# A change to a kernel

A Trainium2 kernel in raw Bass. Each change is traced through the code before it is run; then its result is given, and at the end why.

## The inputs

From the reference program:

~~~python
D_MODEL = 1024
BATCH = 1
SEQ = 512
DEPTH = 1
GRID_W = 64
CTX_LEN = 256
MIX_WIDTH = D_MODEL
POOL_WIDTH = MIX_WIDTH // 2
N_POOL_GROUPS = 4
POOL_GROUP_DIM = POOL_WIDTH // N_POOL_GROUPS
POOL_WINDOWS = (2, 4, 8, 16)
ATTN_WIDTH = MIX_WIDTH - POOL_WIDTH
N_HEADS = 8
HEAD_DIM = ATTN_WIDTH // N_HEADS
NA_KH = 8
NA_KW = 16
NA_QB = 16
NA_KB = 32
NA_NCB = GRID_W // NA_QB
D_FF = 4 * D_MODEL
N_MOD = 6
EPS = 1e-6
N_MEM = 256
MLA_HEADS = 4
QK_NOPE = 128
QK_ROPE = 64
QK_HEAD = QK_NOPE + QK_ROPE
V_HEAD = 128
Q_LORA = 384
KV_LORA = 256
ROPE_THETA = 10000.0
Q_BLOCK = 128
HG_HEADS = 4
HG_DK = 128
HG_DV = 128
HG_CHUNK = 64
MEM_HEADS = 4
MEM_HEAD_DIM = 128
MLA_WIDTH = MLA_HEADS * V_HEAD
HG_KWIDTH = HG_HEADS * HG_DK
HG_WIDTH = HG_HEADS * HG_DV
MEM_WIDTH = MEM_HEADS * MEM_HEAD_DIM
MIX_WIDTH_2 = MLA_WIDTH + HG_WIDTH + MEM_WIDTH
D_FF_2 = -(-8 * D_MODEL // (3 * 256)) * 256
IN_WIDTH = Q_LORA + KV_LORA + QK_ROPE + 2 * HG_KWIDTH + 2 * HG_WIDTH + MEM_WIDTH
def setup_inputs(seed=0):
    out = dict(first_inputs(seed))
    for name, value in second_inputs(seed + 1).items():
        if name != "x":
            out[name + "_2"] = value
    return out
def setup_inputs(seed=0):
    import zlib
    import numpy as np
    out = dict(_drawn_inputs(seed))
    spreads = {}
    factors = {'rpb': 8.0,
     'q_a_norm_2': 3.98,
     'mla_q_norm_2': 4.108,
     'mla_k_norm_2': 4.073,
     'hg_lb_logits_2': 8.0,
     'hg_out_norm_2': 4.307,
     'mem_q_norm_2': 3.57,
     'mla_out_norm_2': 3.622,
     'mem_out_norm_2': 3.83,
     'norm_ffn_2': 2.766}
    for name, (base, spread) in spreads.items():
        noise = np.random.default_rng([zlib.crc32(name.encode()), seed]).standard_normal(out[name].shape)
        drawn = base * np.exp(spread * noise) if base else spread * noise
        out[name] = __import__('jax').numpy.asarray(drawn.astype(out[name].dtype))
    for name, factor in factors.items():
        out[name] = (out[name] * factor).astype(out[name].dtype)
    return out
~~~

## The kernel

This version passes the check below. Parts that the changes do not touch are left out, as marked.

~~~python
import itertools
from collections import Counter, namedtuple
import numpy as np
import concourse.bass as bass
from concourse import mybir
F32 = mybir.dt.float32
F32R = mybir.dt.float32r
U8 = mybir.dt.uint8
I32 = mybir.dt.int32
ALU = mybir.AluOpType
ACT = mybir.ActivationFunctionType
AX = mybir.AxisListType.X
# ... lines 13 to 18 left out
BESIDE = (22, 23, 24, 25, 0, 1, 2, 3, 4, 5, 18, 19, 20, 21)
VEC = {}
def _vec_layout():
    at = 0
# ... lines 23 to 36 left out
    def tile(name, m, ks, raw=False):
        plan.extend((name, k, m, raw) for k in ks)
# ... lines 39 to 58 left out
    for half in range(2):
# ... lines 60 to 68 left out
        tile("w_in_2", m, range(8))
    wide("w_in_2", 14, range(8))
    for m in BESIDE:
        tile("w_in_2", m, range(8))
# ... lines 73 to 82 left out
    for half in range(2):
# ... lines 84 to 97 left out
    lo, hi = WIDE.get(name, (0, 0))
    return lo <= m < hi
def _tables():
    place, split, count, final, key = {}, {}, [], {}, {}
    times = Counter(b[:3] for b in PLAN if b)
    for at, b in enumerate(PLAN):
# ... lines 104 to 113 left out
    for at, b in enumerate(PLAN):
# ... lines 115 to 141 left out
        self.engine, self.met = engine, {}
    def wait_ge(self, sem, value):
        if value > self.met.get(sem.name, 0):
            self.engine.wait_ge(sem, value)
            self.met[sem.name] = value
SIGNALS = (
# ... lines 148 to 151 left out
    "summed root "
    "ones sel silu_c mod_mm mod_row mod_col mod_ab coef_a mod_acc mod_sum mod_late coef_b coef_c "
    "sq add_v add_g hi mult full rest_v rest_g lo "
    "x_scaled "
    "u pad q k v_a v_v pooled pool_mm pool_y bias "
    "scores biased top expd recip scaled turned turned_sb weighed attended "
    "mix y y_sq m_sq k_mem v_mem post sq_sum "
# ... lines 159 to 166 stand in the diff
def before(**stages):
    n = [0, *itertools.accumulate(stages.values())]
    return namedtuple("Before", stages)(*n[:-1])
SQ = before(x=8, c=8, xt=8, f=9, h3=8, lat=5, om=4, x2=12)
ADD_V = before(x=4, c=7, m=7, xt=1, h3=1, x2=1)
ADD_G = before(y=7, f=6, lat=3, om=3, x2=3)
SQ_SUM = before(xt=2, h3=2, x2=2)
HI = before(first=16, mix=8, hm=8, h2=8, b=32, h3=16, lat=5, ml=4, h4=8, fb=22)
MULT = before(hc=8, h2=8)
FULL = before(first=16, hm=8, h2=8)
REST = before(first=8, hm=4, h2=8)
LO = before(b=32, h3=16, lat=5, ml=4, h4=8, fb=22)
# ... lines 179 to 186 stand in the diff
def logged(name):
    return 2 * ROOTS.index(name) + 1
def summed(name):
    return SUMMED.index(name) + 1
# ... lines 191 to 193 left out
NEAR, MEM0, LAT0, MEM1, LAT1 = 16, 32, 48, 16, 32
# ... lines 195 to 208 left out
def _banks():
# ... lines 210 to 222 left out
    for half in range(2):
# ... lines 224 to 236 left out
    for half in range(2):
        for m in range(11):
            turn(("w_gate_2", 11 * half + m), ("w_up_2", 11 * half + m))
# ... lines 240 to 245 stand in the diff
    bias_in = (s.bias0_in, s.bias1_in)
    row_in = [(s.rows0, s.rows1, s.rows2, s.rows3)[i] for i in ROW_SIGNAL]
    K = 1024
    base = 16512
    def at(name, offset, shape, dt=F32):
        return nc.alloc_sbuf_tensor_at(name, shape, dt, offset=base + offset)
# ... lines 252 to 257 left out
    tm = [at("tmp", (88 + 2 * i) * K, [128, 512]) for i in range(4)]
    rs = [at("rs", (96 + 2 * i) * K, [128, 512]) for i in range(2)]
    acc = [at("acc", (100 + 2 * i) * K, [128, 512]) for i in range(2)]
# ... lines 261 to 263 left out
    ones = at("ones", t0 + 5312, [128, 128])
    mod = at("mod", t0 + 5824, [128, 48, 2])
    coef = at("coef", t0 + 6208, [128, 5, 8])
    lb = at("lb", t0 + 6368, [128, 4, 4])
    eps = at("eps", t0 + 6432, [128, 1])
    small = [at("small", t0 + 6464 + 32 * i, [128, 8]) for i in range(6)]
    R = t0 + 6656
# ... lines 271 to 310 left out
    Z = R + 30 * K
# ... lines 312 to 315 left out
    qM = at("qM", Z + 33 * K, [128, 4, 512])
# ... lines 317 to 319 left out
    gg = at("gg", Z, [128, 4, 512])
    P2 = [at("P", Z + (53 + i) * K, [128, 256]) for i in range(3)]
    PT2 = [at("PTs", Z + (56 + i) * K, [128, 256]) for i in range(2)]
    c32 = [at("c", R + (14 + 2 * i if i < 4 else 10) * K, [128, 512]) for i in range(5)]
    cH = [at("cH", Z + (8 + 2 * i if i < 4 else 41) * K, [128, 512], F32R) for i in range(5)]
    cL = [at("cL", Z + (24 + 2 * i if i < 4 else 43) * K, [128, 512], F32R) for i in range(5)]
    kg = at("kg", R + 12 * K, [128, 512])
# ... lines 327 to 333 stand in the diff
    vl = at("vl", Z + 24 * K, [128, 4, 512])
    col = at("col", Z + 32 * K, [128, 4])
    P3 = [at("P", Z + (33 + 2 * i) * K, [128, 512]) for i in range(3)]
    PT3 = [at("PTs", Z + (20 + 2 * i) * K, [128, 512]) for i in range(2)]
    mlH = at("mlH", R, [128, 4, 512], F32R)
    mlL = at("mlL", Z + 53 * K, [128, 4, 512], F32R)
# ... lines 340 to 344 left out
    banks = nc.alloc_psum_tensor("bank", [128, 8, 512], F32)
    bank = [banks[:, i, :] for i in range(8)]
    STAT = bank[7]
    def vc(name, j=0):
        p = VEC[name][0] + j
        return vecs[:, p:p + 1]
    def vcs(name):
        p, n = VEC[name]
# ... lines 353 to 358 stand in the diff
    def run(ap, m, second):
        return view(ap, m * second, [[2 * m, 512 // (2 * m)], [1, m]])
    def queries(ap, m, chunk, chunks=4):
        return view(ap, m, [[chunk, chunks], [2 * m, 64 // m], [1, m]])
# ... lines 363 to 369 left out
    def logs_f(which, n):
        return lf[:, which + 2, :] if n else bank[2 * which]
# ... lines 372 to 379 stand in the diff
        return i // 4 % 2
    def tensor_program():
        pe = Queue(nc.tensor)
        matmul, transpose = nc.tensor.matmul, nc.tensor.transpose
        freed = [None] * 8
        def claim(b):
            if freed[b]:
                pe.wait_ge(*freed[b])
            return bank[b]
# ... lines 389 to 398 left out
        def tile(name, m, ks, outs, part=None, beside=None):
            for n, k in enumerate(ks):
                if part is not None and n not in part:
                    continue
                w_h, w_l, raise_ = weights(name, k, m)
                for o, x in outs:
                    x_h, x_l, sem, value = x(k)
                    pe.wait_ge(sem, value)
                    mm = products(o, w_h, w_l, x_h, x_l, n == 0, n == len(ks) - 1)
                if raise_:
                    mm.then_inc(s.product, 1)
                if beside is not None:
                    beside(k)
# ... lines 412 to 423 left out
        def rows(name, m0, ks, tokens, outs, beside=None):
# ... lines 425 to 436 left out
        def statistic(name, parts, n=512):
            o = claim(7)
            for i, (sq, lo, hi) in enumerate(parts):
                mm = matmul(o[:, 0:n], ones[lo:hi, :], sq, start=i == 0, stop=i == len(parts) - 1)
            mm.then_inc(s.summed, 1)
            freed[7] = s.root, logged(name)
# ... lines 443 to 486 left out
        def late_column(sec, j, at_=0):
# ... lines 488 to 501 left out
        freed[7] = s.root, logged("x")
# ... lines 503 to 508 left out
        freed[6] = s.mod_row, 4
# ... lines 510 to 550 left out
        def value_rows_of_first():
            outs = [claim(i) for i in range(6)]
# ... lines 553 to 555 left out
        def near_scores(i):
            p, nb = divmod(i, 4)
# ... lines 558 to 560 left out
            outs = [claim(b), claim(b + 1)]
# ... lines 562 to 576 left out
        def near_values(i):
            p, nb = divmod(i, 4)
# ... lines 579 to 642 left out
        freed[7] = s.post, 16
        outs = [claim(BANK["mem_v", i]) for i in range(2)]
# ... lines 645 to 651 left out
        freed[6] = s.add_v, ADD_V.xt + 1
        freed[7] = s.mult, MULT.h2 + 8
# ... lines 654 to 659 left out
        for half in range(2):
# ... lines 661 to 702 left out
        def X3(k):
# ... lines 704 to 710 left out
        freed[7] = s.post2, 16
        freed[1] = s.post2, 8
# ... lines 713 to 720 left out
        freed[1] = s.add_v, ADD_V.h3 + 1
# ... lines 722 to 727 left out
            tile("w_in_2", 6 + h, range(8), [(claim(b), X3)])
# ... lines 729 to 737 left out
        def recurrence(which):
            ee, aa = EE[which], AA[which]
            for n, h in enumerate((which, which + 2)):
# ... lines 741 to 798 left out
                if which:
                    yield
# ... lines 801 to 809 stand in the diff
            return cH[3 + k][:, :], cL[3 + k][:, :], s.lo, LO.lat + k + 4
        def swap_halves(n, dst, sem, value):
            b = BANK["rope", n]
            o = claim(b)
# ... lines 814 to 828 stand in the diff
                w_h, w_l, raise_ = weights("w_ukv_2", k, 4, 4)
                x_h, x_l, sem, value = CK(k)
                pe.wait_ge(sem, value)
                for i, o in enumerate(outs):
                    t = slice(256 * n + 128 * i, 256 * n + 128 * i + 128)
                    mm = products(o, x_h[:, t], x_l[:, t], w_h, w_l, k == 0, k == 1)
            if n == 0:
                mm.then_inc(s.vl_mm, 1)
            else:
                mm.then_inc(s.product, 1)
            for i in range(2):
                freed[BANK["vl", 2 * n + i]] = (s.vl_a if i else s.vl_v), n + 1
        def MM(k):
            if k < 4:
                return mlH[:, k, :], mlL[:, k, :], s.lo, LO.ml + k + 1
            j = k - 4
# ... lines 845 to 859 stand in the diff
                if d == 25:
                    pe.wait_ge(s.add_g, ADD_G.lat + 3)
                    statistic("lk", [(acc[1][:, :], 0, 128)])
                if d == 27:
                    swap_halves(2, kg[:, :], s.kg_g, 1)
            elif d < 30:
                j = d - 28
                if j == 0:
                    o = claim(7)
                    pe.wait_ge(s.root, rooted("lk"))
# ... lines 870 to 872 left out
                    mm.then_inc(s.col, 1)
# ... lines 874 to 888 left out
            elif d < 56:
                i = PART[d]
                if d == 44:
                    pe.wait_ge(s.add_g, ADD_G.om + 3)
                    statistic("om", [(acc[0][:, :], 0, 128)])
                b = BANK["part", i]
                lo = 4 if i < 8 else 8
# ... lines 896 to 909 stand in the diff
                turn(memory, i - 2)
            if 0 <= i - 3 < memory.n:
                h, nb = divmod(i - 3, 4)
                if nb == 0:
                    claim(3)
                pe.wait_ge(s.v_mem, 2)
                weigh(memory, i - 3, bank[3][:, 128 * nb:128 * nb + 128],
                      [vM[:, n, 128 * h:128 * h + 128] for n in range(2)])
                if nb == 3:
                    freed[3] = s.attended, 4 + h + 1
        def latent_item(i):
# ... lines 921 to 927 stand in the diff
            if 0 <= i - 2 < latent.n:
                turn(latent, i - 2)
            if 0 <= i - 3 < latent.n:
                h, nb = divmod(i - 3, 4)
                b = latent.o(i - 3)
                if nb == 0:
                    claim(b)
                pe.wait_ge(s.vl_a, 2)
                pe.wait_ge(s.vl_v, 2)
# ... lines 937 to 968 left out
        for half in range(2):
# ... lines 970 to 985 left out
    def scalar_program():
# ... lines 987 to 1004 left out
        def copy(dst, src, sem, scale=None):
            if scale is None:
                activation(dst, src, ACT.Copy).then_inc(sem, 1)
            else:
                activation(dst, src, ACT.Copy, scale=scale).then_inc(sem, 1)
        def root(name, features, dst, n=512, at_=0):
            act.wait_ge(s.summed, summed(name))
            activation(dst[:, 0:n], STAT[:, at_:at_ + n], ACT.Ln, bias=eps[:, 0:1], scale=1.0 / features).then_inc(s.root, 1)
            act.wait_ge(s.root, logged(name))
            activation(dst[:, 0:n], dst[:, 0:n], ACT.Exp, scale=-0.5).then_inc(s.root, 1)
        def square(dst, src, sem):
            activation(dst, src, ACT.Square).then_inc(sem, 1)
# ... lines 1017 to 1024 stand in the diff
            act.wait_ge(s.turned, g + 1)
            act.wait_ge(s.weighed, max(a.base, g - 1))
            copy(a.PT[i % 2][:, 0:w], bank[a.pt(i)][:, 0:w], s.turned_sb)
# ... lines 1028 to 1030 left out
        for j in range(8):
            act.wait_ge(s.xq1_in if j >= 4 else s.xq0_in, 16)
            square(xsq[:, j, :], xq[:, j, :], s.sq)
            if j == 3:
                act.wait_ge(s.ones, 3)
# ... lines 1036 to 1040 left out
        def first_norm(j):
            act.wait_ge(s.coef_a, j // 2 + 1)
            act.wait_ge(s.x_scaled, j + 1)
            activation(hH[:, j, :], xq[:, j, :], ACT.Identity, bias=mod[:, j, 0:1],
                       scale=coef[:, 0, j:j + 1]).then_inc(s.hi, 1)
        def context_high(j):
            act.wait_ge(s.mult, MULT.hc + j + 1)
            activation(hcH[:, j, :], tm[j % 2][:, 0:256], ACT.Identity, bias=mod[:, j, 1:2],
                       scale=coef[:, 1, j:j + 1]).then_inc(s.hi, 1)
# ... lines 1050 to 1101 left out
        def near_exponent(i):
            sm = small[i % 6]
# ... lines 1104 to 1113 left out
        def near_out(i):
            p, nb = divmod(i, 4)
# ... lines 1116 to 1187 left out
        for j in range(8):
            act.wait_ge(s.mult, MULT.h2 + j + 1)
            activation(hH[:, j, :], bank[2 + j % 2], ACT.Identity, bias=mod[:, 24 + j, 0:1],
                       scale=coef[:, 3, j:j + 1]).then_inc(s.hi, 1)
# ... lines 1192 to 1209 left out
        for half in range(2):
# ... lines 1211 to 1321 left out
        for which in range(2):
# ... lines 1323 to 1327 left out
        def recurrence(which):
            ee, px = EE[which], PX[which]
            for n, h in enumerate((which, which + 2)):
# ... lines 1331 to 1348 left out
                activation(lb[:, which, :], view(px[:, 1, :], 127, [[128, 4]]), ACT.Exp).then_inc(r_ex[which], 1)
                act.wait_ge(r_mm[which], mm0 + 8)
                for c in range(3):
                    d = slice(128 * c, 128 * c + 128)
                    activation(ek[:, d], px[:, 0, d], ACT.Exp, bias=px[:, 1, 128 * c + 127:128 * c + 128],
                               scale=-1.0).then_inc(r_ex[which], 1)
# ... lines 1355 to 1367 left out
                if n:
                    act.wait_ge(s.summed, summed(f"hg{which}"))
                square(tm[which][:, :], bank[b], r_a[which])
                yield
                if which:
# ... lines 1373 to 1389 stand in the diff
        def latent_high(m):
# ... lines 1391 to 1400 stand in the diff
            act.wait_ge(s.qp_sq, j + 1)
            copy(qp[:, j, :], qp[:, j, :], s.qp_g, vc("mla_q_r"))
        def gated_high(j):
            act.wait_ge(s.gg_n, j + 1)
            copy(hH[:, j, :], gg[:, j, :], s.mix2_hi)
        def dense(d):
# ... lines 1407 to 1415 left out
                ahead("w_out_2", 7, 0)
            elif d == 41:
# ... lines 1418 to 1431 stand in the diff
                act.wait_ge(s.kg, 1)
                square(krs[:, :], kg[:, :], s.k_sq)
                act.wait_ge(s.k_sq, 1)
                copy(kg[:, :], kg[:, :], s.kg_g, vc("mla_k_r"))
# ... lines 1436 to 1446 left out
            if d == 29:
                for h in range(4):
                    act.wait_ge(s.gg, h + 1)
                    activation(gg[:, h, :], gg[:, h, :], ACT.Silu).then_inc(s.gg_silu, 1)
                nc.scalar.preload_act_table_set("natural_log_exp_and_others")
            if d in (30, 31):
                query_rope(d - 30)
# ... lines 1454 to 1463 stand in the diff
                    act.wait_ge(s.col_sb, 1)
                else:
                    act.wait_ge(s.product, done("w_ukv_2", 1, 7))
                i = 1 if d == 39 else 3
                copy(vl[:, i, :], bank[BANK["vl", i]], s.vl_a, col[:, i:i + 1])
            if d == 44:
                act.wait_ge(s.add_g, ADD_G.om + 3)
                root("om", 512, tm[0])
        def memory_out(i):
            h, nb = divmod(i, 4)
            if nb < 3:
                return
            act.wait_ge(s.weighed, MEM0 + i + 1)
            copy(oM[:, h, :], bank[3], s.attended)
            act.wait_ge(s.attended, 4 + h + 1)
            if h == 0:
                act.wait_ge(s.summed, summed("lq"))
                square(acc[0][:, :], oM[:, 0, :], s.sq)
            else:
                if h == 1:
                    act.wait_ge(s.summed, summed("hg2"))
                else:
                    act.wait_ge(s.add_g, ADD_G.om + h - 1)
                square(tm[0][:, :], oM[:, h, :], s.sq)
        def latent_out(i):
            h, nb = divmod(i, 4)
            if nb < 3:
                return
            o = bank[latent.o(i)]
            act.wait_ge(s.weighed, LAT0 + i + 1)
            copy(mlH[:, h, :], o, s.hi, vc("mla_out_norm_2", h))
            if h == 0:
                act.wait_ge(s.summed, summed("om"))
                square(acc[0][:, :], o, s.sq)
# ... lines 1498 to 1504 stand in the diff
                held[t] = s.add_g, ADD_G.x2 + h
        def attend(a, i, out_):
# ... lines 1507 to 1513 left out
        for step in STEPS:
# ... lines 1515 to 1525 left out
            if step.latent in (3, 4):
                for j in (2 * step.latent - 6, 2 * step.latent - 5):
                    act.wait_ge(s.om_n, j + 1)
# ... lines 1529 to 1554 left out
        for half in range(2):
# ... lines 1556 to 1572 left out
    def vector_program():
        dve = Queue(nc.vector)
        tt, ts, stt = nc.vector.tensor_tensor, nc.vector.tensor_scalar, nc.vector.scalar_tensor_tensor
# ... lines 1576 to 1578 left out
        def late_rows(n):
            nonlocal late_n
            for _ in range(n):
# ... lines 1582 to 1590 left out
                else:
                    dve.wait_ge(s.mod_acc, late_n)
                    stt(out=sums, in0=w, scalar=ck, in1=sums, op0=ALU.mult, op1=ALU.add).then_inc(s.mod_acc, 1)
                late_n += 1
        def late_vector(sec, at_=0, last=None):
# ... lines 1596 to 1598 left out
        def top(a, i):
            nc.vector.tensor_reduce(small[i % 6][:, 0:1], bank[a.sc(i)][:, 0:a.w(i)], AX, ALU.max, negate=True).then_inc(
                s.biased, 1)
        def normalize(a, i):
            g, w, sm = a.base + i, a.w(i), small[i % 6]
            dve.wait_ge(s.expd, g + 1)
            nc.vector.reciprocal(sm[:, 2:3], sm[:, 1:2]).then_inc(s.recip, 1)
            dve.wait_ge(s.recip, a.one + i + 1)
            ts(a.P[i % 3][:, 0:w], a.P[i % 3][:, 0:w], sm[:, 2:3], None, ALU.mult).then_inc(s.scaled, 1)
        nc.vector.memset(ones[:, :], 1.0).then_inc(s.ones, 1)
        nc.vector.memset(eps[:, :], EPS).then_inc(s.ones, 1)
        nc.vector.memset(cond[:, :, :], 0.0).then_inc(s.ones, 1)
        for j in range(0, 8, 2):
            dve.wait_ge(s.sq, SQ.x + j + 2)
            tt(xsq[:, j, :], xsq[:, j, :], xsq[:, j + 1, :], ALU.add).then_inc(s.add_v, 1)
        dve.wait_ge(s.ident_in, 16)
        for i in range(2):
            tt(sel[:, i, :], ident[:, 64 * i:64 * i + 2], ident[:, 64 * i + 32:64 * i + 34], ALU.add).then_inc(s.sel, 1)
# ... lines 1617 to 1622 stand in the diff
            nc.vector.tensor_copy(mrow[quarter % 2][:, :], bank[6]).then_inc(s.mod_row, 1)
        def first_coefficients(quarter):
            f0 = 2 * quarter
            dve.wait_ge(s.mod_col, quarter + 1)
            tt(view(mod[:, f0, :], 0, [[16, 2], [2, 2], [1, 2]]),
               STAT[:, 0:8].rearrange("p (s j c) -> p s j c", j=2, c=2),
               view(vcs("b_mod"), f0, [[8, 2], [1, 2], [0, 2]]), ALU.add).then_inc(s.mod_ab, 1)
            dve.wait_ge(s.mod_ab, quarter + 1)
            stt(out=view(coef[:, 0, f0:f0 + 2], 0, [[8, 2], [1, 2]]),
                in0=view(mod[:, 8 + f0, :], 0, [[1, 2], [2, 2]]), scalar=1.0,
                in1=view(vcs("g_pre_mix"), f0, [[0, 2], [1, 2]]), op0=ALU.add, op1=ALU.mult).then_inc(s.coef_a, 1)
        def scaled(j):
            tt(xq[:, j, :], xq[:, j, :], rs[0][:, :], ALU.mult).then_inc(s.x_scaled, 1)
        def first_norm(quarter):
# ... lines 1637 to 1639 left out
            for i in range(2):
                j = 2 * quarter + i
                dve.wait_ge(s.rest_g if i else s.rest_v, REST.first + n)
                ts(tm[i][:, :], xq[:, j, :], coef[:, 0, j:j + 1], mod[:, j, 0:1], ALU.mult, ALU.add).then_inc(s.full, 1)
# ... lines 1644 to 1717 left out
        def near_top(i):
            p, nb = divmod(i, 4)
# ... lines 1720 to 1725 left out
        def near_normalize(i):
            sm = small[i % 6]
# ... lines 1728 to 1772 left out
        stt(out=coef[:, 3, :], in0=mod[:, 32:40, 0], scalar=1.0, in1=vcs("g_pre_mlp"), op0=ALU.add,
            op1=ALU.mult).then_inc(s.coef_b, 1)
# ... lines 1775 to 1834 left out
        for half in range(2):
            for m in range(16 * half, 16 * half + 16):
                b = bank[BANK["w_mlp_in", m]]
                dve.wait_ge(s.relu, m + 1)
                stt(out=b, in0=b, scalar=0.0, in1=tm[m % 3][:, :], op0=ALU.max, op1=ALU.mult).then_inc(s.relu_sq, 1)
# ... lines 1840 to 1846 left out
            if half:
# ... lines 1848 to 1850 left out
                tt(lb[:, 1, :], l0, lb[:, 0, :], ALU.subtract).then_inc(s.lb_v, 1)
                tt(lb[:, 2, :], l1, lb[:, 0, :], ALU.subtract).then_inc(s.lb_v, 1)
# ... lines 1853 to 1859 left out
                ts(lb[:, 2, :], lb[:, 3, :], -1.0, 1.0, ALU.mult, ALU.add).then_inc(s.lb_v, 1)
                dve.wait_ge(s.mod_late, 4)
                tt(coef[:, 4, :], mod[:, 40:48, 0], vcs("g_post_mlp"), ALU.mult).then_inc(s.coef_c, 1)
            for m in range(8):
# ... lines 1864 to 1869 stand in the diff
                    dve.wait_ge(s.product, done("w_mlp_out", 31, m))
                    dve.wait_ge(s.y_half, m + 1)
# ... lines 1872 to 1880 left out
        def second_norm(i):
            t = slice(256 * i, 256 * i + 256)
            root_ = STAT[:, t] if i else bank[1][:, t]
            dve.wait_ge(s.root, rooted(("post_a", "post_b")[i]))
            for n in range(9):
                if n < 8:
                    b = bank[(0, 5)[n % 2]][:, 0:256]
                    if 8 * i + n >= 2:
                        dve.wait_ge(s.lo, LO.h3 + 8 * i + n - 1)
# ... lines 1890 to 1942 left out
        def recurrence(which):
            ee, aa, px, states = EE[which], AA[which], PX[which], tm[which]
            for n, h in enumerate((which, which + 2)):
# ... lines 1946 to 1981 left out
                second = view(px[:, :, :], 64, [[128, 4], [512, 2], [1, 64]])
# ... lines 1983 to 1997 left out
                if n:
                    dve.wait_ge(s.summed, summed(f"hg{which}"))
# ... lines 2000 to 2014 left out
                dve.wait_ge(s.root, rooted(f"hg{h}"))
                dve.wait_ge(r_a[which], a0 + 2)
# ... lines 2017 to 2027 stand in the diff
                        (kg[:, :], s.kg) if t == 9 else (gg[:, t - 10, :], s.gg))
            dve.wait_ge(s.product, done("w_in_2", 7, m))
            tt(dst, bank[BANK["w_in_2", m]], rsx[:, :], ALU.mult).then_inc(sem, 1)
        def latent_low(m):
            dve.wait_ge(s.hi, HI.lat + m + 1)
            dve.wait_ge(s.lat, m + 1)
            g = vc("q_a_norm_2", m) if m < 3 else vc("kv_a_norm_2", m - 3)
            stt(out=cL[m][:, :], in0=c32[m][:, :], scalar=g, in1=cH[m][:, :].bitcast(F32), op0=ALU.mult,
                op1=ALU.subtract).then_inc(s.lo, 1)
        def gated(h):
            dve.wait_ge(s.gg_silu, h + 1)
            dve.wait_ge(r_v[h % 2], 5 * (h // 2) + 5)
            tt(gg[:, h, :], gg[:, h, :], lf[:, h, :], ALU.mult).then_inc(s.gg_n, 1)
        def rope(n, dst):
            b, t, r_ = bank[BANK["rope", n]], tm[1][:, :], (n + 1) % 3
            dve.wait_ge(s.rope_mm, r_ + 1)
            dve.wait_ge(s.trig, 2)
            dve.wait_ge(s.summed, summed("hg3"))
            dve.wait_ge(s.rope, 3 * r_)
            tt(t, b, sinT[:, :], ALU.mult).then_inc(s.rope, 1)
# ... lines 2048 to 2075 stand in the diff
            if d == 26:
                latent_low(2)
            if d == 27:
                latent_low(3)
                latent_low(4)
            if d == 28:
                rope(2, kg[:, :])
                dve.wait_ge(s.col, 1)
                nc.vector.tensor_copy(col[:, :], STAT[:, 0:4]).then_inc(s.col_sb, 1)
            if d in (29, 30):
                j = d - 29
                dve.wait_ge(s.product, done("w_uq_2", 2, 4 + j))
                dve.wait_ge(s.root, rooted("lq"))
                tt(qp[:, j, :], bank[BANK["w_uq_2", 4 + j]], rs[1][:, :], ALU.mult).then_inc(s.qp, 1)
            if 31 <= d < 35:
                h = d - 31
                dve.wait_ge(s.product, done("w_uq_2", 2, h))
                tt(qn[:, h, :], bank[BANK["w_uq_2", h]], rs[1][:, :], ALU.mult).then_inc(s.qn, 1)
# ... lines 2094 to 2096 left out
            if d in (32, 33):
                rope(d - 32, qp[:, d - 32, :])
            if 35 <= d < 39:
                h = d - 35
                dve.wait_ge(s.product, done("w_ukv_2", 1, h))
# ... lines 2102 to 2110 stand in the diff
                    dve.wait_ge(s.vl_mm, 1)
                    dve.wait_ge(s.col_sb, 1)
                else:
                    dve.wait_ge(s.product, done("w_ukv_2", 1, 7))
                ts(vl[:, i, :], bank[BANK["vl", i]], col[:, i:i + 1], None, ALU.mult).then_inc(s.vl_v, 1)
            if d - 1 in PART:
                i = PART[d - 1]
                m = i % 8
# ... lines 2119 to 2134 stand in the diff
                dve.wait_ge(s.scores, g + 1)
                tt(o, o, cs[:, O_CAUSAL:O_CAUSAL + 128], ALU.add).then_inc(s.biased, 1)
# ... lines 2137 to 2151 stand in the diff
                    dve.wait_ge(s.attended, 4 + j + 1)
                    stt(out=oM[:, j, :], in0=oM[:, j, :], scalar=vc("mem_out_norm_2", j), in1=tm[0][:, :], op0=ALU.mult,
                        op1=ALU.mult).then_inc(s.om_n, 1)
        for which in range(2):
# ... lines 2156 to 2174 left out
        dve.wait_ge(s.root, rooted("ol"))
# ... lines 2176 to 2193 left out
        for half in range(2):
# ... lines 2195 to 2211 left out
    def gpsimd_program():
        pool = Queue(nc.gpsimd)
        tt = nc.gpsimd.tensor_tensor
# ... lines 2215 to 2260 left out
        def bias(h):
# ... lines 2262 to 2307 left out
        for half in range(2):
# ... lines 2309 to 2358 left out
        def dense(d):
# ... lines 2360 to 2373 left out
            if d in (13, 15, 19):
                pool.wait_ge(s.sq, SQ.lat + (2, 3, 5)[(13, 15, 19).index(d)])
                if d == 15:
                    pool.wait_ge(s.add_g, ADD_G.lat + 1)
                sums = acc[1 if d == 19 else 0][:, :]
                tt(sums, sums, tm[3 if d == 15 else 2][:, :], ALU.add).then_inc(s.add_g, 1)
# ... lines 2380 to 2395 stand in the diff
                pool.wait_ge(s.sq, SQ.om + h + 1)
                if h > 1:
                    pool.wait_ge(s.add_g, ADD_G.om + h - 1)
                tt(acc[0][:, :], acc[0][:, :], tm[0][:, :], ALU.add).then_inc(s.add_g, 1)
        def latent_item(i):
            if i - 3 > 3 and (i - 3) % 4 == 3:
                h = (i - 3) // 4
                if h > 1:
                    pool.wait_ge(s.add_g, ADD_G.x2 + h - 1)
# ... lines 2405 to 2423 left out
        for half in range(2):
# ... lines 2425 to 2514 left out
    for n, (nb, c0) in enumerate(((0, 0), (1, 8), (3, 32))):
# ... lines 2516 to 2527 left out
        lo = w // 2
# ... lines 2529 to 2540 left out
def _arrays(i):
# ... lines 2542 to 2544 left out
    rope = w2[:, 640:704]
# ... lines 2546 to 2552 left out
    mats.update(w_in_2=w2, w_uq_2=uq, w_ukv_2=ukv)
# ... lines 2554 to 2559 left out
    mq, mk = i["mla_q_norm_2"][0], i["mla_k_norm_2"][0]
# ... lines 2561 to 2594 left out
~~~

## The check

Each version is built for the chip and then run in the instruction-level simulator with its race detector on. The run must end, and the outputs must be finite and agree with the reference within bounds. A version can fail by a data race, a semaphore race, a deadlock, NaN or inf, wrong values, a read of memory that it has not written, or a refusal by the build. The simulator fills memory that was never written with NaN and refuses most reads of bytes that still belong to an earlier tile.

## Change 1, to the kernel above

~~~diff
--- before.py
+++ after.py
@@ -159,8 +159,8 @@
     "mk_sq mk_n relu relu_sq y_half y_full lb_v lb_a "
     "y_part post2 add2 x_copied f_raw sig gate kk q_raw q_silu masks angle trig vt_a vt_v "
     "r0_mm r0_cp r0_px r0_v r0_ex r0_a r0_g r1_mm r1_cp r1_px r1_v r1_ex r1_a r1_g "
-    "mq mq_sq mq_n gg om_n gg_silu gg_n "
-    "lat qp qp_sq qp_g kg k_sq kg_g rope_mm rope qn qn_sq q_n kn kn_sq k_n col col_sb vl_mm vl_a vl_v "
+    "mq mq_sq roots_mm roots_col gg om_n gg_silu gg_n "
+    "lat qp qp_sq qp_g kg k_sq kg_g rope_mm rope qn qn_sq kn kn_sq kb k_n col col_sb vl_mm vl_a vl_v "
     "mix2_hi mix2 part x2_s x2 x2_copy ga silu_g gm gu x_out"
 ).split()
 Signals = namedtuple("Signals", SIGNALS)
@@ -179,8 +179,8 @@
 NORMS = [("x", 0), ("x", 2), ("x", 4), ("ctx", 0), ("x", 6), ("ctx", 2), ("ctx", 4), ("ctx", 6)]
 def normed(which, j):
     return NORMS.index((which, j - j % 2))
-ROOTS = ("x ctx mem mix pre_mlp mk0 mk1 mk2 mk3 post_a post_b h3 mq0 mq1 mq2 mq3 hg0 hg1 hg2 hg3 lq lk q0 q1 q2 q3 "
-         "k0 k1 k2 k3 om ol ffn").split()
+ROOTS = ("x ctx mem mix pre_mlp mk0 mk1 mk2 mk3 post_a post_b h3 mq hg0 hg1 hg2 hg3 lq lk q k "
+         "om ol ffn").split()
 SUMMED = ROOTS
 def rooted(name):
     return 2 * ROOTS.index(name) + 2
@@ -240,6 +240,7 @@
         turn(*(("w_down_2", 8 * half + m) for m in range(8)))
     return of
 BANK = _banks()
+KEY_BANKS = (0, 1, 6, 2)
 def build(nc, xt, xn, ctxt, memt, pos, wall, vec, cst, invc, hmask, rpbw, poolw, out):
     s = Signals(*[nc.alloc_semaphore(f"s_{n}") for n in SIGNALS])
     raw_in = (s.raw0, s.raw1, s.raw2, s.raw3)
@@ -327,7 +328,11 @@
     krs = at("krs", Z + 61 * K, [128, 512])
     qp = at("qp", Z + 45 * K, [128, 2, 512])
     qsq = at("qsq", Z + 49 * K, [128, 2, 512])
-    rh = [at("rh", at_, [128, 512]) for at_ in (Z + 58 * K, R + 10 * K)]
+    mroot = at("mroot", R + 10 * K, [128, 512])
+    hroot = at("hroot", Z + 58 * K, [128, 512])
+    msq = [tm[2], tm[3], acc[0], acc[1]]
+    hsq = [tm[2], tm[3], acc[1], at("hsq", R + 10 * K, [128, 512])]
+    halves = at("halves", Z + 32 * K + 256, [128, 2, 32])
     qn = at("qn", R + 14 * K, [128, 4, 512])
     kn = at("kn", Z, [128, 4, 512])
     kp = at("kp", Z + 16 * K, [128, 2, 512])
@@ -353,6 +358,11 @@
         return vecs[:, p:p + n]
     def view(ap, off, dims):
         return bass.AP(ap.tensor, ap.offset + off, [list(ap.ap[0])] + dims)
+    def qcols(n):
+        return view(coef[:, 2 * n, :], 0, [[1, 16]])
+    def qcol(n, i):
+        h, nb = divmod(i, 4)
+        return coef[:, 2 * n + nb // 2, 4 * (nb % 2) + h:4 * (nb % 2) + h + 1]
     ident = cs[:, O_ID:O_ID + 128]
     perm = cs[:, O_PERM:O_PERM + 128]
     cc = vcs("cc")
@@ -372,8 +382,8 @@
     def logs_k(which, n):
         return PX[which][:, 0, :] if n else bank[2 * which + 1]
     NA = namedtuple("NA", "n base one w sc pt o P PT scale")
-    memory = NA(16, MEM0, MEM1, lambda i: 256, lambda i: i % 2, lambda i: 2, lambda i: 3, P2, PT2, 128.0 ** -0.5)
-    latent = NA(16, LAT0, LAT1, lambda i: 128 * (i % 4 + 1), lambda i: (0, 1, 6)[i % 3], lambda i: 2, lambda i: (3, 7)[i // 4 % 2], P3, PT3, 192.0 ** -0.5)
+    memory = NA(16, MEM0, MEM1, lambda i: 256, lambda i: i % 2, lambda i: 2, lambda i: 3, P2, PT2, lambda i: qcol(0, i))
+    latent = NA(16, LAT0, LAT1, lambda i: 128 * (i % 4 + 1), lambda i: (0, 1, 6)[i % 3], lambda i: 2, lambda i: (3, 7)[i // 4 % 2], P3, PT3, lambda i: qcol(1, i))
     def near_bank(i):
         return (6, 4)[i % 2]
     def near_sum(i):
@@ -801,9 +811,21 @@
                 pe.wait_ge(r_a[which], a0 + 3)
                 statistic(f"hg{h}", [(tm[which][:, :], 0, 128)])
                 yield
-        def query_statistic(m):
-            pe.wait_ge(s.mq_sq, m + 1)
-            statistic(f"mq{m}", [(tm[2 + m % 2][:, :], 0, 128)])
+        def four_heads(name, squares, more=()):
+            o = claim(7)
+            for h in range(4):
+                mm = matmul(o[32 * h:32 * h + 32, :], ones[:, 0:32], squares[h][:, :], start=True, stop=not more)
+            for h, (w, sq) in enumerate(more):
+                mm = matmul(o[32 * h:32 * h + 32, :], halves[:, w, :], sq, start=False, stop=True)
+            mm.then_inc(s.summed, 1)
+            freed[7] = s.root, logged(name)
+        def turn_roots(name, n, roots):
+            o = claim(7)
+            pe.wait_ge(s.root, rooted(name))
+            for c in range(0, 512, 128):
+                mm = transpose(o[:, c:c + 128], roots[:, c:c + 128], ident)
+            mm.then_inc(s.roots_mm, 1)
+            freed[7] = s.roots_col, n + 1
         def CQ(k):
             return cH[k][:, :], cL[k][:, :], s.lo, LO.lat + k + 1
         def CK(k):
@@ -814,15 +836,13 @@
             pe.wait_ge(sem, value)
             matmul(o, perm, dst, start=True, stop=True).then_inc(s.rope_mm, 1)
             freed[b] = s.rope, 3 * (n + 1) % 9 + 1
-        def query_head(h):
-            lo = 64 * (h % 2)
-            pe.wait_ge(s.qn_sq, h + 1)
-            pe.wait_ge(s.qp_sq, h // 2 + 1)
-            statistic(f"q{h}", [(tm[2 + h % 2][:, :], 0, 128), (qsq[lo:lo + 64, h // 2, :], lo, lo + 64)])
-        def key_head(h):
-            pe.wait_ge(s.kn_sq, h + 1)
-            pe.wait_ge(s.k_sq, 1)
-            statistic(f"k{h}", [(tm[2 + h % 2][:, :], 0, 128), (krs[0:64, :], 0, 64)])
+        def key_roots():
+            outs = [claim(b) for b in KEY_BANKS]
+            pe.wait_ge(s.root, rooted("k"))
+            for h in range(4):
+                matmul(outs[h], ones[32 * h:32 * h + 1, :], hroot[32 * h:32 * h + 1, :], start=True, stop=True
+                       ).then_inc(s.kb, 1)
+                freed[KEY_BANKS[h]] = s.k_n, 2 * h + 2
         def value_rows(n):
             outs = [claim(BANK["vl", 2 * n + i]) for i in range(2)]
             for k in range(2):
@@ -845,15 +865,18 @@
             return hH[:, j, :], hL[:, j, :], s.mix2, j + 1
         def dense(d):
             if d < 28:
-                t, half = divmod(d, 2)
+                t, second = divmod(d, 2)
                 b = BANK["w_in_2", BESIDE[t]]
-                if half == 0:
+                if not second:
                     claim(b)
-                tile("w_in_2", BESIDE[t], range(8), [(bank[b], X3)], range(4 * half, 4 * half + 4))
+                tile("w_in_2", BESIDE[t], range(8), [(bank[b], X3)], range(4 * second, 4 * second + 4))
                 freed[b] = ((s.mq, t + 1) if t < 4 else (s.lat, t - 3) if t < 9 else (s.kg, 1) if t == 9
                             else (s.gg, t - 9))
-                if half and 1 <= t <= 4:
-                    query_statistic(t - 1)
+                if d == 9:
+                    pe.wait_ge(s.mq_sq, 4)
+                    four_heads("mq", msq)
+                if d == 13:
+                    turn_roots("mq", 0, mroot)
                 if d == 24:
                     pe.wait_ge(s.add_g, ADD_G.lat + 2)
                     statistic("lq", [(acc[0][:, :], 0, 128)])
@@ -896,14 +919,23 @@
                 tile("w_out_2", i % 8, range(lo, lo + 4), [(claim(b), MM)])
                 freed[b] = s.part, i + 1
         def head_statistics(d):
-            if 33 <= d < 37:
-                query_head(d - 33)
-            if 37 <= d < 41:
-                key_head(d - 37)
+            if d == 35:
+                pe.wait_ge(s.qn_sq, 4)
+                pe.wait_ge(s.qp_sq, 2)
+                pe.wait_ge(s.ones, 9)
+                four_heads("q", hsq, [(h % 2, qsq[:, h // 2, :]) for h in range(4)])
+            if d == 37:
+                turn_roots("q", 1, hroot)
+            if d == 40:
+                pe.wait_ge(s.kn_sq, 4)
+                pe.wait_ge(s.k_sq, 1)
+                four_heads("k", hsq, [(0, krs[:, :])] * 4)
+            if d == 42:
+                key_roots()
         def memory_item(i):
             if i < memory.n:
                 h, nb = divmod(i, 4)
-                pe.wait_ge(s.mq_n, h + 1)
+                pe.wait_ge(s.mq, h + 1)
                 pe.wait_ge(s.mk_n, h + 1)
                 scores(memory, i, [(qM[:, h, 128 * nb:128 * nb + 128], kM[:, h, :], 0, 256, True, True)])
             if 0 <= i - 2 < memory.n:
@@ -921,7 +953,8 @@
             if i < latent.n:
                 h, nb = divmod(i, 4)
                 lo, n = 64 * (h % 2), 128 * (nb + 1)
-                pe.wait_ge(s.q_n, 2 * h + 2)
+                pe.wait_ge(s.qn, h + 1)
+                pe.wait_ge(s.rope, 3 * (h // 2) + 6)
                 pe.wait_ge(s.k_n, 2 * h + 2)
                 scores(latent, i, [(qn[:, h, 128 * nb:n], kn[:, h, 0:n], 0, n, True, False),
                                    (qp[lo:lo + 64, h // 2, 128 * nb:n], kp[lo:lo + 64, h // 2, 0:n], 0, n, False, True)])
@@ -1017,8 +1050,9 @@
         def exponent(a, i):
             g, w = a.base + i, a.w(i)
             act.wait_ge(s.top, a.one + i + 1)
+            act.wait_ge(s.roots_col, 1 if a is memory else 2)
             act.wait_ge(s.turned, max(a.base, g - 2))
-            activation(a.P[i % 3][:, 0:w], bank[a.sc(i)][:, 0:w], ACT.Exp, bias=small[i % 6][:, 0:1], scale=a.scale,
+            activation(a.P[i % 3][:, 0:w], bank[a.sc(i)][:, 0:w], ACT.Exp, bias=small[i % 6][:, 0:1], scale=a.scale(i),
                        accum_out=small[i % 6][:, 1:2]).then_inc(s.expd, 1)
         def turned(a, i):
             g, w = a.base + i, a.w(i)
@@ -1373,17 +1407,11 @@
                     yield
                 if n:
                     act.wait_ge(r_v[which], 5)
-                else:
-                    act.wait_ge(s.mq_n, 3 + which)
                 root(f"hg{h}", 128, rs[which])
                 yield
-        def query_root(m):
-            if m >= 2:
-                act.wait_ge(s.mq_n, m - 1)
-            root(f"mq{m}", 128, rs[m % 2])
         def latent_square(m):
             act.wait_ge(s.lat, m + 1)
-            act.wait_ge(s.summed, summed(("post_b", "mq2", "mq3", "h3", "mq2")[m]))
+            act.wait_ge(s.summed, summed("mq"))
             if m == 4:
                 act.wait_ge(s.add_g, ADD_G.lat + 1)
             square((acc[0], tm[2], tm[3], acc[1], tm[2])[m][:, :], c32[m][:, :], s.sq)
@@ -1391,10 +1419,6 @@
             if m == 4:
                 act.wait_ge(r_v[0], 10)
             copy(cH[m][:, :], c32[m][:, :], s.hi, vc("q_a_norm_2", m) if m < 3 else vc("kv_a_norm_2", m - 3))
-        def head_root(name, n):
-            if n >= 2:
-                act.wait_ge(s.q_n if n < 6 else s.k_n, 2 * (n - 1) if n < 6 else 2 * (n - 5))
-            root(name, 192, rh[n % 2])
         def query_rope(j):
             act.wait_ge(s.qp, j + 1)
             square(qsq[:, j, :], qp[:, j, :], s.qp_sq)
@@ -1418,14 +1442,14 @@
                 ahead("w_ukv_2", 1, 7)
             elif d < 56:
                 ahead("w_out_2", 7 if d < 48 else 11, PART[d] % 8)
-            if d % 2 == 0 and 4 <= d <= 10:
-                query_root(d // 2 - 2)
             if d % 2 == 0 and 2 <= d <= 8:
                 m = d // 2 - 1
                 act.wait_ge(s.mq, m + 1)
-                if m >= 2:
-                    act.wait_ge(s.summed, summed(f"mq{m - 2}"))
-                square(tm[2 + m % 2][:, :], qM[:, m, :], s.mq_sq)
+                if m in (0, 2):
+                    act.wait_ge(s.summed, summed("h3"))
+                square(msq[m][:, :], qM[:, m, :], s.mq_sq)
+            if d == 10:
+                root("mq", 128, mroot)
             if d % 2 == 0 and 10 <= d <= 18:
                 latent_square(d // 2 - 5)
             if d == 20:
@@ -1454,10 +1478,11 @@
             if d in (32, 33):
                 gated_high(2 * d - 64)
                 gated_high(2 * d - 63)
-            if 34 <= d < 38:
-                head_root(f"q{d - 34}", d - 34)
-            if 38 <= d < 42:
-                head_root(f"k{d - 38}", d - 34)
+            if d == 36:
+                root("q", 192, hroot)
+            if d == 41:
+                act.wait_ge(s.roots_mm, 2)
+                root("k", 192, hroot)
             if d in (39, 42):
                 if d == 39:
                     act.wait_ge(s.vl_mm, 1)
@@ -1498,7 +1523,7 @@
             else:
                 t = 2 + h % 2
                 if h == 1:
-                    act.wait_ge(s.summed, summed("k3"))
+                    act.wait_ge(s.summed, summed("k"))
                     held[2] = held[3] = None
                 room(t)
                 square(tm[t][:, :], o, s.sq)
@@ -1617,6 +1642,8 @@
         dve.wait_ge(s.sel, 2)
         tt(sel[:, 2, :], sel[:, 0, :], sel[:, 1, :], ALU.add).then_inc(s.sel, 1)
         dve.wait_ge(s.vec_in, 16)
+        tt(vc("mem_k"), vc("mem_k"), vc("mem_q"), ALU.mult).then_inc(s.ones, 1)
+        tt(vc("mla_k_n"), vc("mla_k_n"), vc("mla_q_n"), ALU.mult).then_inc(s.ones, 1)
         def first_vectors(quarter):
             dve.wait_ge(s.mod_mm, 2 * quarter + 2)
             dve.wait_ge(s.mod_col, max(0, quarter - 1))
@@ -1864,6 +1891,7 @@
                 if half == 0:
                     if m < 4:
                         dve.wait_ge(s.root, rooted(f"mk{m}"))
+                        dve.wait_ge(s.ones, 5)
                         stt(out=kM[:, m, :], in0=kM[:, m, :], scalar=vc("mem_k"), in1=rs[m % 2][:, 0:256],
                             op0=ALU.mult, op1=ALU.mult).then_inc(s.mk_n, 1)
                 elif m < 7:
@@ -2017,11 +2045,9 @@
                 stt(out=lf[:, h, :], in0=lf[:, h, :], scalar=vc("hg_out_norm_2", h), in1=rs[which][:, :],
                     op0=ALU.mult, op1=ALU.mult).then_inc(r_v[which], 1)
                 yield
-        def query_norm(m):
-            dve.wait_ge(s.root, rooted(f"mq{m}"))
-            dve.wait_ge(s.mq, m + 1)
-            stt(out=qM[:, m, :], in0=qM[:, m, :], scalar=vc("mem_q"), in1=rs[m % 2][:, :], op0=ALU.mult,
-                op1=ALU.mult).then_inc(s.mq_n, 1)
+        def root_columns(n, scale):
+            dve.wait_ge(s.roots_mm, n + 1)
+            ts(qcols(n), view(STAT, 0, [[32, 16]]), scale, None, ALU.mult).then_inc(s.roots_col, 1)
         def taken(t):
             m = BESIDE[t]
             dst, sem = ((qM[:, t, :], s.mq) if t < 4 else (c32[t - 4][:, :], s.lat) if t < 9 else
@@ -2048,28 +2074,19 @@
             tt(dst, dst, cosT[:, :], ALU.mult).then_inc(s.rope, 1)
             dve.wait_ge(s.rope, 3 * r_ + 2)
             tt(dst, dst, t, ALU.add).then_inc(s.rope, 1)
-        def query_head(h):
-            lo, r_ = 64 * (h % 2), rh[h % 2]
-            dve.wait_ge(s.root, rooted(f"q{h}"))
-            dve.wait_ge(s.qn, h + 1)
-            stt(out=qn[:, h, :], in0=qn[:, h, :], scalar=vc("mla_q_n"), in1=r_[:, :], op0=ALU.mult,
-                op1=ALU.mult).then_inc(s.q_n, 1)
-            pp = qp[lo:lo + 64, h // 2, :]
-            dve.wait_ge(s.rope, 3 * (h // 2) + 6)
-            tt(pp, pp, r_[lo:lo + 64, :], ALU.mult).then_inc(s.q_n, 1)
         def key_head(h):
-            lo, r_ = 64 * (h % 2), rh[h % 2]
-            dve.wait_ge(s.root, rooted(f"k{h}"))
+            lo, r_ = 64 * (h % 2), bank[KEY_BANKS[h]]
+            dve.wait_ge(s.kb, h + 1)
             dve.wait_ge(s.kn, h + 1)
-            stt(out=kn[:, h, :], in0=kn[:, h, :], scalar=vc("mla_k_n"), in1=r_[:, :], op0=ALU.mult,
+            stt(out=kn[:, h, :], in0=kn[:, h, :], scalar=vc("mla_k_n"), in1=r_, op0=ALU.mult,
                 op1=ALU.mult).then_inc(s.k_n, 1)
             dve.wait_ge(s.rope, 3)
             tt(kp[lo:lo + 64, h // 2, :], kg[lo:lo + 64, :], r_[lo:lo + 64, :], ALU.mult).then_inc(s.k_n, 1)
         def dense(d):
             if d % 2 == 0 and 2 <= d <= 28:
                 taken(d // 2 - 1)
-            if d % 2 == 0 and 4 <= d <= 10:
-                query_norm(d // 2 - 2)
+            if d == 14:
+                root_columns(0, 128.0 ** -0.5)
             if d == 25:
                 latent_low(0)
                 latent_low(1)
@@ -2102,9 +2119,14 @@
                 dve.wait_ge(s.root, rooted("lk"))
                 dve.wait_ge(s.mix2, h + 1)
                 tt(kn[:, h, :], bank[BANK["w_ukv_2", h]], rs[0][:, :], ALU.mult).then_inc(s.kn, 1)
-                query_head(h)
-            if 39 <= d < 43:
-                key_head(d - 39)
+            if d == 31:
+                for w in range(2):
+                    for lo in (0, 64):
+                        nc.vector.memset(halves[lo:lo + 64, w, :], float(lo == 64 * w)).then_inc(s.ones, 1)
+            if d == 38:
+                root_columns(1, 192.0 ** -0.5)
+            if d == 43:
+                key_head(0)
             if d in (39, 42):
                 i = 0 if d == 39 else 2
                 if d == 39:
@@ -2119,16 +2141,22 @@
                 dve.wait_ge(s.product, done("w_out_2", 7 if i < 8 else 11, m))
                 dve.wait_ge(s.part, max(0, i - 7))
                 tt(xT[:, m, :], xT[:, m, :], bank[BANK["part", i]], ALU.add).then_inc(s.part, 1)
+        def scaled_top(a, i):
+            sm = small[i % 6][:, 0:1]
+            ts(sm, sm, a.scale(i), None, ALU.mult).then_inc(s.top, 1)
         def memory_item(i):
+            if 0 <= i - 1 < memory.n:
+                normalize(memory, i - 1)
             if i < memory.n:
                 g = MEM0 + i
                 dve.wait_ge(s.scores, g + 1)
                 top(memory, i)
                 dve.wait_ge(s.biased, MEM1 + i + 1)
-                ts(small[i % 6][:, 0:1], small[i % 6][:, 0:1], memory.scale, None, ALU.mult).then_inc(s.top, 1)
-            if 0 <= i - 1 < memory.n:
-                normalize(memory, i - 1)
+                dve.wait_ge(s.roots_col, 1)
+                scaled_top(memory, i)
         def latent_item(i):
+            if 0 <= i - 1 < latent.n:
+                normalize(latent, i - 1)
             if i < latent.n:
                 g, w = LAT0 + i, latent.w(i)
                 o = bank[latent.sc(i)][:, w - 128:w]
@@ -2137,15 +2165,19 @@
                 dve.wait_ge(s.biased, LAT1 + 2 * i + 1)
                 top(latent, i)
                 dve.wait_ge(s.biased, LAT1 + 2 * i + 2)
-                ts(small[i % 6][:, 0:1], small[i % 6][:, 0:1], latent.scale, None, ALU.mult).then_inc(s.top, 1)
-            if 0 <= i - 1 < latent.n:
-                normalize(latent, i - 1)
-            if i >= 6 and i % 4 == 2:
-                h = i // 4 - 1
+                dve.wait_ge(s.roots_col, 2)
+                scaled_top(latent, i)
+            if i == 0:
+                key_head(1)
+            if i == 1:
+                key_head(2)
+                key_head(3)
+            if i in (7, 11, 15, 18):
+                h = (7, 11, 15, 18).index(i)
                 dve.wait_ge(s.hi, HI.ml + h + 1)
                 dve.wait_ge(s.sq, SQ.x2 + h + 1)
-                stt(out=mlL[:, h, :], in0=bank[latent.o(4 * h)], scalar=vc("mla_out_norm_2", h), in1=mlH[:, h, :].bitcast(F32),
-                    op0=ALU.mult, op1=ALU.subtract).then_inc(s.lo, 1)
+                stt(out=mlL[:, h, :], in0=bank[latent.o(4 * h)], scalar=vc("mla_out_norm_2", h),
+                    in1=mlH[:, h, :].bitcast(F32), op0=ALU.mult, op1=ALU.subtract).then_inc(s.lo, 1)
             if i in (2, 3):
                 dve.wait_ge(s.root, rooted("om"))
                 for j in (2 * i - 4, 2 * i - 3):
@@ -2380,16 +2412,17 @@
             if 31 <= d < 35:
                 h = d - 31
                 pool.wait_ge(s.qn, h + 1)
-                if h >= 2:
-                    pool.wait_ge(s.summed, summed(f"q{h - 2}"))
-                tt(tm[2 + h % 2][:, :], qn[:, h, :], qn[:, h, :], ALU.mult).then_inc(s.qn_sq, 1)
+                pool.wait_ge(s.add_g, ADD_G.lat + 3)
+                pool.wait_ge(s.summed, summed("lk"))
+                pool.wait_ge(s.lo, LO.lat + 5)
+                tt(hsq[h][:, :], qn[:, h, :], qn[:, h, :], ALU.mult).then_inc(s.qn_sq, 1)
             if 32 <= d < 36:
                 mixed_low(d - 32, gg[:, d - 32, :])
-            if 35 <= d < 39:
-                h = d - 35
+            if 36 <= d < 40:
+                h = d - 36
                 pool.wait_ge(s.kn, h + 1)
-                pool.wait_ge(s.summed, summed(f"q{2 + h}" if h < 2 else f"k{h - 2}"))
-                tt(tm[2 + h % 2][:, :], kn[:, h, :], kn[:, h, :], ALU.mult).then_inc(s.kn_sq, 1)
+                pool.wait_ge(s.summed, summed("q"))
+                tt(hsq[h][:, :], kn[:, h, :], kn[:, h, :], ALU.mult).then_inc(s.kn_sq, 1)
         def memory_item(i):
             if i - 3 > 3 and (i - 3) % 4 == 3:
                 h = (i - 3) // 4
~~~

### Trace

1. Hunks in order.
 - SIGNALS drops `mq_n` and `q_n`, adds `roots_mm`, `roots_col`, `kb`. ROOTS replaces the four `mq*`, `q*` and `k*` entries by one each.
 - `KEY_BANKS = (0, 1, 6, 2)`.
 - Buffers: `mroot` (R+10K), `hroot` (Z+58K), `msq`, `hsq`, `halves` (Z+32K+256) replace `rh`; `qcols`/`qcol` reuse `coef` rows 0 to 3; the `scale` of `memory` and `latent` becomes a column.
 - PE: `four_heads`, `turn_roots`, `key_roots`; calls at d = 9, 13, 35, 37, 40, 42; score waits change.
 - ACT: `exponent` waits `roots_col`; hg roots lose `mq_n`; roots at d = 10, 36, 41; squares go to `msq`.
 - DVE: two vector products on `s.ones`; `root_columns`; `key_head` reads PSUM; `halves` memsets; `normalize` moves before `top`; the `mlL` steps move to i = 7, 11, 15, 18.
 - Pool: squares go to `hsq`, keys at d = 36 to 39.

2. `s.ones` count. Printed DVE increments are three memsets, two products (5), four `halves` memsets (9), all on one queue. Waits are 3, 5 and 9. PE waits 9 at d = 35 and DVE issues the memsets at d = 31, which matches. The `kM` step waits 5, which also covers the later read of `mla_k_n` on the same engine.

3. `halves`: 2*32*4 = 256 bytes at Z+32K+256; `col` takes 16 bytes at Z+32K, `vl` ends at Z+32K, `P3` begins at Z+33K. w = 0 holds ones on partitions 0 to 63, w = 1 on 64 to 127, zeros elsewhere, so every byte is written. With h % 2 it picks the old `lo:lo+64` half. For `krs` all 128 partitions are now read; `square(krs[:, :], kg[:, :], ...)` writes them all and `kp` uses both halves of `kg`, so the ignored half is finite.

4. `four_heads` writes partitions 32h to 32h+31 of bank 7 with M = 32. Do four `start=True` matmuls in one bank clear each other? The Trainium skill's PSUM page makes the zero region bank × written quadrants, and the four quadrants differ. The later `start=False` matmuls add only in their own quadrant. All 128 partitions are written before ACT reads `STAT`. Column starts 0/32/64/96 are those the TensorE page lists.

5. Column layout. The transpose of chunk c = 128*nb puts head h at column 128*nb + 32h. `view(STAT, 0, [[32, 16]])` takes k = 4nb + h. `qcols(n)` starts at flat 16n; `qcol` gives (2n + nb//2)*8 + 4*(nb%2) + h = 16n + 4nb + h. For i = 0, 6, 15 the k values are 0, 9, 15 on both sides. Flat end 32 lies inside 40. Printed readers of `coef` rows 0, 1 and 3 belong to the first block, long before d = 14.

6. Arithmetic. The query root is positive and per token, and the token is the partition of the scores, so it can move into `scale`. `top` is a negated maximum multiplied by the same column. `mem_q` and `mla_q_n` move onto the keys as products per feature. The rope gains stay in `qp_g` and `kg_g`. The causal table is added to unnormalised scores; its value is not printed.

7. mq phase. ACT writes `msq` at d = 2 to 8 after `summed("h3")`. PE waits `mq_sq` 4 at d = 9, whose last input is PE's tile of d = 7: no cycle. The mq sum stands where `mq3` stood, so ROOTS order holds against hg0. `latent_square` waits `summed("mq")` before reusing `tm[2]`, `tm[3]`, `acc`.

8. R+10K holds `mroot`, then `c32[4]`, then `hsq[3]`. ACT writes `mroot` at d = 10 and PE reads it at d = 13. DVE waits `roots_mm` 1 at d = 14 and writes `c32[4]` at d = 18. Pool writes `hsq[3]` at d = 34 after `s.lo` LO.lat + 5, which is `latent_low(4)`'s read; ACT's reads precede it. Occupants of R+10K before d = 10 stand in lines left out.

9. hg roots lost `mq_n`: does anything still read `rs`? The mq path no longer uses it. Earlier DVE work is ordered through `s.mq`, `mq_sq` and the summed matmuls. This closes.

10. Bank 7. After d = 13 `freed[7]` is `roots_col` 1, signalled at DVE d = 14. DVE's `taken(6)` before it needs PE's tile of d = 13, issued before the transpose. A hg sum between those points would wait on DVE; the step order is left out. At d = 37/38 the same pair closes: DVE's last input is `kn` h = 3, from earlier PE tiles.

11. `hroot`: ACT writes q at d = 36, PE transposes at d = 37, and ACT waits `roots_mm` 2 before k. `key_roots` waits `rooted("k")` and reads rows 0, 32, 64, 96 with K = 1, each into its own bank, so no two row tiles share a bank. `mlL` overlaps Z+58K, but DVE has waited `kb` 4 before its first write there.

12. Pool. `hsq` uses `tm[2]`, `tm[3]`, `acc[1]`, R+10K. Before qn squares it waits `add_g` lat + 3, `summed("lk")` and LO.lat + 5, which cover all former readers. Key squares wait `summed("q")`. PE's d = 35 needs Pool's d = 34, and PE's d = 40 needs Pool's d = 39; neither runs backward.

13. Key banks against the latent items. `key_head(0)` at DVE d = 43 gives `k_n` 2, freeing bank 0 for score 0. DVE item 0 then runs `key_head(1)`, `k_n` 4: bank 1 and score 1. DVE item 1 needs score 1 and, through `normalize(latent, 0)`, ACT's exponent of item 0, then gives 8, freeing bank 6 for score 2 and bank 2 for the first transpose at PE item 2. No cycle. For i = 4, h = 1 wants `k_n` 4, already met. PE's `om` sum at d = 44 forces memory out before then; memory items still between d = 42 and 44 would matter, and that schedule is left out.

14. Rope waits. `rope(2)` counts 1 to 3, `rope(0)` 4 to 6, `rope(1)` 7 to 9; the score wait is 6 for heads 0 and 1, 9 for heads 2 and 3. Right values.

15. `normalize(i - 1)` before `top(i)` needs `expd`, whose `top` was issued one item earlier; ACT needs the transpose of i - 3, normalised earlier still. The `mlL` step of h = 0 at item 7 comes before PE reuses bank 3 at item 11; h = 1 at item 11 before bank 7 at item 15. `latent_out`'s `tm` reuse waits `summed("k")`.

16. Operands: `scale` as a [128, 1] SBUF column is a form the ScalarE page gives; `key_head` has one PSUM input per instruction, as the PSUM page demands. Net semaphores rise by one.

17. No fault follows from the printed lines. The riskiest new access is `hsq[3]`/`mroot` at R+10K, closed by `pool.wait_ge(s.lo, LO.lat + 5)` and DVE's `roots_mm` wait. The remaining risk is the unprinted step order around banks 7 and 0 to 2, where a deadlock would show. Forecast: it passes.

Verdict before the run: it passes the check (chance of passing: 77 in 100).

### Result

The version passed the check. It also gave the right result on a Trainium2 chip.

## Why change 1 passed

A near version failed with a data race:

~~~text
RaceCondition: Serialization hazard (Pool instruction with Q7 core 4 writing SBUF partitions 64-79 then Pool instruction with Q7 core 0 writing SBUF partitions 64-79): the earlier instruction is Pool instruction #233 and engine Pool is only synchronized with Pool instructions through #230 when the current instruction issues; two Q7 cores both reading, or both writing, the same 16 SBUF partitions at the same time can corrupt data and hang the Pool engine (seen on trn2 hardware). Make the Pool engine wait for the earlier instruction's completion before it issues the current one.
Earlier instruction:
[cut]
~~~

From that version to this one:

~~~diff
--- before.py
+++ after.py
@@ -2120,4 +2120,8 @@
                 dve.wait_ge(s.mix2, h + 1)
                 tt(kn[:, h, :], bank[BANK["w_ukv_2", h]], rs[0][:, :], ALU.mult).then_inc(s.kn, 1)
+            if d == 31:
+                for w in range(2):
+                    for lo in (0, 64):
+                        nc.vector.memset(halves[lo:lo + 64, w, :], float(lo == 64 * w)).then_inc(s.ones, 1)
             if d == 38:
                 root_columns(1, 192.0 ** -0.5)
@@ -2406,8 +2410,4 @@
                 sums = acc[1 if d == 19 else 0][:, :]
                 tt(sums, sums, tm[3 if d == 15 else 2][:, :], ALU.add).then_inc(s.add_g, 1)
-            if d == 30:
-                for w in range(2):
-                    for lo in (0, 64):
-                        nc.gpsimd.memset(halves[lo:lo + 64, w, :], float(lo == 64 * w)).then_inc(s.ones, 1)
             if 31 <= d < 35:
                 h = d - 31
~~~

The place that could most easily have broken is the fill of `halves`, whose two column groups are each set by two half-partition memsets. This version issues them on the Vector engine: `nc.vector.memset(halves[lo:lo + 64, w, :], float(lo == 64 * w)).then_inc(s.ones, 1)`. PE's `pe.wait_ge(s.ones, 9)` orders its reads after them: three memsets, two products and these four make nine.

The near version issued the same four memsets with `nc.gpsimd.memset`, back to back and with no wait. The message states the rule: two Q7 cores both writing the same 16 partitions at the same time can corrupt data and hang the Pool engine, so Pool must wait for the earlier instruction.

In a Pool instruction the cores count from the operand's start partition. A start of 64 puts core 0 on partitions 64-79; a start of 0 puts core 4 there. The message names core 4 then core 0 on those partitions. The earlier instruction is therefore one that starts at partition 0 and spans more than 64 partitions, since a 64-partition memset from 0 reaches only core 3; so it is none of the four memsets, and the printed lines do not tell which Pool instruction it was. Vector memsets have no Q7 cores, so the hazard goes.

The trace in hindsight. The forecast was right. The trace's step 3 checked the bytes, and step 2 the count of nine, of the Vector memsets; both hold, though neither weighed the start partition of 64, which the near version shows to be the danger on Pool. Step 17 instead named `hsq[3]` at R+10K as riskiest.

Step 16's count of semaphores holds too. The diff drops `mq_n` and `q_n` and adds `roots_mm`, `roots_col` and `kb`, so three less two is one. 

Steps 6, 8, 10 and 13 rested on left-out lines: the causal table, earlier users of R+10K, and the step order around banks 7 and 0 to 2. The pass settles these doubts for the simulator, and the right result on the chip agrees.

To carry over. When work on partial partitions is placed on Pool, check each neighbouring Pool instruction's start partition: where different Q7 cores reach the same 16 partitions, Pool needs a wait between them, or the work can go on the Vector engine.
